# A change to a kernel

A Trainium2 kernel in Tile. Each change is traced through the code before it is run; then its result is given, and at the end why.

## The inputs

From the reference program:

~~~python
D_MODEL = 2048
BATCH = 1
SEQ = 256
DEPTH = 1
NORM_EPS = 1e-5
DILATED_CONFIGS = ((128, 1), (512, 4), (2048, 16))
N_ATTN_GROUPS = 3
ATTN_HEADS_PER_GROUP = 8
ATTN_HEAD_DIM = 128
ATTN_WIDTH = N_ATTN_GROUPS * ATTN_HEADS_PER_GROUP * ATTN_HEAD_DIM
ATTN_OUT_WIDTH = ATTN_HEADS_PER_GROUP * ATTN_HEAD_DIM
ATTN_BLOCK = 128
ROPE_DIMS = ATTN_HEAD_DIM // 4
ROPE_THETA = 500000.0
SSD_INNER = 2 * D_MODEL
SSD_HEAD_DIM = 64
SSD_HEADS = SSD_INNER // SSD_HEAD_DIM
SSD_GROUPS = 8
SSD_HEADS_PER_GROUP = SSD_HEADS // SSD_GROUPS
SSD_STATE = 128
SSD_CONV = 4
SSD_CHUNK = 128
SSD_CONV_CH = SSD_INNER + 2 * SSD_GROUPS * SSD_STATE
N_BRANCHES = 2
SPLIT_SIZES = (ATTN_WIDTH, ATTN_WIDTH, ATTN_WIDTH, ATTN_OUT_WIDTH, SSD_INNER, SSD_CONV_CH, SSD_HEADS, N_BRANCHES * D_MODEL)
D_IN_PROJ = sum(SPLIT_SIZES)
kernel_name = "hybrid_dilated_attn_ssd_gated_block"
_drawn_inputs = setup_inputs
def setup_inputs(seed: int = 0) -> dict:
    key = jax.random.key(seed)
    ks = jax.random.split(key, 16)
    f32 = jnp.float32
    x = jax.random.normal(ks[0], (BATCH, SEQ, D_MODEL), f32)
    positions = (jnp.arange(SEQ, dtype=jnp.int32)[None, :]
                 + jax.random.randint(ks[1], (BATCH, 1), 0, 4096, dtype=jnp.int32))
    norm_w = 1.0 + 0.02 * jax.random.normal(ks[2], (DEPTH, D_MODEL), f32)
    w_in = jax.random.normal(ks[3], (DEPTH, D_MODEL, D_IN_PROJ), f32) * D_MODEL ** -0.5
    conv_w = jax.random.normal(ks[4], (DEPTH, SSD_CONV, SSD_CONV_CH), f32) * SSD_CONV ** -0.5
    conv_b = 0.02 * jax.random.normal(ks[5], (DEPTH, SSD_CONV_CH), f32)
    dt0 = jnp.exp(jax.random.uniform(ks[6], (DEPTH, SSD_HEADS), f32, math.log(1e-3), math.log(1e-1)))
    dt_bias = dt0 + jnp.log(-jnp.expm1(-dt0))
    a_log = jnp.log(jax.random.uniform(ks[7], (DEPTH, SSD_HEADS), f32, 1.0, 16.0))
    d_skip = 1.0 + 0.02 * jax.random.normal(ks[8], (DEPTH, SSD_HEADS), f32)
    ssd_norm_w = 1.0 + 0.02 * jax.random.normal(ks[9], (DEPTH, SSD_INNER), f32)
    w_attn_br = jax.random.normal(ks[10], (DEPTH, ATTN_OUT_WIDTH, D_MODEL), f32) * ATTN_OUT_WIDTH ** -0.5
    w_ssd_br = jax.random.normal(ks[11], (DEPTH, SSD_INNER, D_MODEL), f32) * SSD_INNER ** -0.5
    gate_b = 0.02 * jax.random.normal(ks[12], (DEPTH, N_BRANCHES, D_MODEL), f32)
    w_out = jax.random.normal(ks[13], (DEPTH, D_MODEL, D_MODEL), f32) * D_MODEL ** -0.5
    final_norm_w = 1.0 + 0.02 * jax.random.normal(ks[14], (D_MODEL,), f32)
    return {"x": x, "positions": positions, "norm_w": norm_w, "w_in": w_in, "conv_w": conv_w,
            "conv_b": conv_b, "dt_bias": dt_bias, "a_log": a_log, "d_skip": d_skip,
            "ssd_norm_w": ssd_norm_w, "w_attn_br": w_attn_br, "w_ssd_br": w_ssd_br,
            "gate_b": gate_b, "w_out": w_out, "final_norm_w": final_norm_w}
def setup_inputs(seed=0):
    import zlib
    import numpy as np
    out = dict(_drawn_inputs(seed))
    spreads = {}
    factors = {'norm_w': 3.643,
     'conv_b': 15.256,
     'd_skip': 64.0,
     'ssd_norm_w': 28.891,
     'gate_b': 8.0,
     'final_norm_w': 7.75}
    for name, (base, spread) in spreads.items():
        noise = np.random.default_rng([zlib.crc32(name.encode()), seed]).standard_normal(out[name].shape)
        drawn = base * np.exp(spread * noise) if base else spread * noise
        out[name] = jnp.asarray(drawn.astype(out[name].dtype))
    for name, factor in factors.items():
        out[name] = (out[name] * factor).astype(out[name].dtype)
    return out
~~~

## The kernel

This version passes the check below.

~~~python
import math
from contextlib import ExitStack
import numpy as np
import concourse.bacc as bacc
import concourse.bass as bass
import concourse.tile as tile
from concourse import mybir
from concourse.bass_utils import run_bass_kernel_spmd
from concourse.masks import make_identity
from concourse._compat import with_exitstack
F32 = mybir.dt.float32
FR = mybir.dt.float32r
BF = mybir.dt.bfloat16
I32 = mybir.dt.int32
AF = mybir.ActivationFunctionType
OP = mybir.AluOpType
PSUM = bass.MemoryType.PSUM
P = 128
S = 256
DM = 2048
KT = DM // P
HEADS = 8
NG = 3
HD = 128
GROUPS = 8
GH = 8
SSD_HEADS = GROUPS * GH
ROT = 32
CONV = 4
EPS = 1e-5
SCALE = HD ** -0.5
NEG = -1e30
C1 = 6.28125
C2 = 1.93500518798828125e-3
C3 = 3.0133989639580249786376953125e-07
C4 = 2.0 * math.pi - C1 - C2 - C3
ROUND = 12582912.0
PI_LOW = 3.1415925
HALF = 2048.0
WARM = 14
@with_exitstack
def block_kernel(ctx: ExitStack, tc: tile.TileContext, a: dict, out: bass.AP):
    nc = tc.nc
    act, dve, pe, sp, pool = nc.scalar, nc.vector, nc.tensor, nc.sync, nc.gpsimd
    consts = ctx.enter_context(tc.tile_pool(name="consts", bufs=1))
    big = ctx.enter_context(tc.tile_pool(name="big", bufs=1))
    wts = ctx.enter_context(tc.tile_pool(name="wts", bufs=2))
    work = ctx.enter_context(tc.tile_pool(name="work", bufs=1))
    psum = ctx.enter_context(tc.tile_pool(name="psum", bufs=1, space=PSUM))
    cs_dram = nc.dram_tensor("cs_rows", (SSD_HEADS, S), F32, kind="Internal").ap()
    def ps(name, cols, bufs):
        return psum.tile([P, cols], F32, name=name, bufs=bufs)
    def ps_main():
        return ps("mm", 512, 4)
    def ps_tp():
        return ps("tp", 512, 2)
    def ps_o():
        return ps("po", 512, 1)
    def ps_sc():
        return ps("sc", 512, 1)
    def w_tile(name, cols, bufs):
        return work.tile([P, cols], F32, name=name, bufs=bufs)
    def g1():
        return w_tile("g1", 256, 5)
    def s1():
        return w_tile("s1", 256, 3)
    def small(name, eng=pool):
        t = consts.tile(list(a[name].shape), F32, name=name + "_sb")
        eng.dma_start(t, a[name])
        return t
    def every_row(dst, name, eng=pool):
        src = a[name]
        eng.dma_start(dst, bass.AP(tensor=src.tensor, offset=src.offset, ap=[[0, dst.shape[0]], [1, src.shape[1]]]))
    pending = []
    def step(n=2):
        for _ in range(n):
            if pending:
                try:
                    next(pending[0])
                except StopIteration:
                    pending.pop(0)
    def flush():
        while pending:
            step()
    def weights(src):
        cols = src.free_size()
        with tc.high_priority(offset=100000):
            raw = wts.tile([P, 1024], F32, name="raw", bufs=4)
            hi = wts.tile([P, 1024], FR, name="hi", bufs=4)
            lo = wts.tile([P, 1024], FR, name="lo", bufs=4)
            sp.dma_start(raw[:, :cols], src)
            act.copy(hi[:, :cols], raw[:, :cols])
            dve.tensor_sub(lo[:, :cols], raw[:, :cols], hi[:, :cols].bitcast(F32))
        return hi, lo
    def project(src, rhs, n=KT):
        step()
        pt = ps_main()
        for k in range(n):
            if k % 8 == 0:
                hi, lo = weights(src[:, k:k + 8].rearrange("p k c -> p (k c)"))
            w = slice(k % 8 * P, (k % 8 + 1) * P)
            pe.matmul(pt, hi[:, w], rhs[:, k].rearrange("p a t -> p (a t)"), start=k == 0, stop=False)
            pe.matmul(pt[:, :S], lo[:, w], rhs[:, k, 0], start=False, stop=k == n - 1)
        return pt
    def evac(dst, pt, scale=1.0, bias=None):
        tmp = g1()
        if bias is not None:
            act.activation(tmp, pt[:, S:], AF.Identity, bias=bias)
            dve.tensor_add(dst, pt[:, :S], tmp)
        elif scale != 1.0:
            act.mul(tmp, pt[:, S:], scale)
            dve.scalar_tensor_tensor(dst, pt[:, :S], scale, tmp, op0=OP.mult, op1=OP.add)
        else:
            act.copy(tmp, pt[:, S:])
            dve.tensor_add(dst, pt[:, :S], tmp)
    def silu_half(dst, half):
        th = g1()
        act.activation(th, half, AF.Tanh)
        dve.scalar_tensor_tensor(dst, th, 1.0, half, op0=OP.add, op1=OP.mult)
    def split(dst, src):
        act.copy(dst[:, 0], src)
        dve.tensor_sub(dst[:, 1], src, dst[:, 0].bitcast(F32))
    with tc.high_priority(offset=100000):
        nw = small("norm_w", sp)
    ones = consts.tile([P, P], F32, name="ones")
    dve.memset(ones, 1.0)
    ident = consts.tile([P, P], F32, name="ident")
    make_identity(nc, ident)
    warm = ps_main()
    for _ in range(WARM):
        pe.matmul(warm[:, :P], ones, ones, start=True, stop=True)
    xs = big.tile([P, KT, 2, S], FR, name="xs")
    xw = big.tile([P, KT, S], F32, name="xw", tag="ysum")
    xsq = big.tile([P, KT, S], F32, name="xsq", tag="oT")
    xu = big.tile([P, KT, 2, S], FR, name="xu", tag="ym")
    def load_x(i):
        k = slice(2 * i, 2 * i + 2)
        with tc.high_priority(offset=100000):
            sp.dma_start(xw[:, k], a["xT"][:, k])
        act.activation(xsq[:, k], xw[:, k], AF.Square)
        if i:
            pool.tensor_add(xsq[:, 0:2], xsq[:, 0:2], xsq[:, k])
        with tc.high_priority(offset=100000):
            for kk in range(2 * i, 2 * i + 2):
                dve.tensor_scalar(xw[:, kk], xw[:, kk], nw[:, kk:kk + 1], None, op0=OP.mult)
            act.copy(xu[:, k, 0], xw[:, k])
            dve.tensor_sub(xu[:, k, 1], xw[:, k], xu[:, k, 0].bitcast(F32))
    def rsqrt_mean(dst, total, n, tmp, tmp2):
        dve.tensor_scalar(tmp, total, 1.0 / n, EPS, op0=OP.mult, op1=OP.add)
        act.activation(tmp2, tmp, AF.Sqrt)
        dve.reciprocal(dst, tmp2)
        dve.tensor_mul(tmp2, dst, dst)
        dve.tensor_mul(tmp2, tmp2, tmp)
        dve.tensor_scalar(tmp2, tmp2, -0.5, 1.5, op0=OP.mult, op1=OP.add)
        dve.tensor_mul(dst, dst, tmp2)
    H = SSD_HEADS
    NV = NG * HD
    def apart(v):
        return v.rearrange("p (a h) -> p h a", h=2)
    def value_product(src, rhs, n, before=None):
        pv = [ps_main(), ps_main()]
        for kc in range(8):
            if before is not None:
                before(kc)
            hi, lo = weights(src[kc])
            for k in range(2):
                kk = kc * 2 + k
                w = slice(k * n, (k + 1) * n)
                x_hi, x_lo = apart(rhs[:, kk, 0]), apart(rhs[:, kk, 1])
                for t in range(2):
                    pe.matmul(pv[t][:, :n], x_hi[:, t], hi[:, w], start=kk == 0, stop=False)
                    pe.matmul(pv[t][:, :n], x_hi[:, t], lo[:, w], start=False, stop=False)
                    pe.matmul(pv[t][:, :n], x_lo[:, t], hi[:, w], start=False, stop=kk == KT - 1)
        return pv
    def values(pv, scale=1.0):
        v = w_tile("v", 2 * NV, 1).rearrange("p (t c) -> p t c", t=2)
        for t in range(2):
            act.mul(v[:, t], pv[t][:, :NV], scale if isinstance(scale, float) else scale[t])
        return v
    tok = consts.tile([P, 5, H], F32, name="tok")
    dt_b = consts.tile([P, H], F32, name="dt_b")
    every_row(dt_b, "dt_bias")
    a_neg = small("a_log")
    pv0 = value_product(a["w_v0"], xu, NV + H, before=load_x)
    pool.tensor_add(xsq[:, 0], xsq[:, 0], xsq[:, 1])
    tot = ps_o()
    for t in range(2):
        pe.matmul(tot[:, t:t + 1], apart(xsq[:, 0])[:, t], ones[:, :1], start=True, stop=True)
    rcol = work.tile([P, 6], F32, name="rcol")
    rsqrt_mean(rcol[:, 0:2], tot[:, 0:2], DM, rcol[:, 2:4], rcol[:, 4:6])
    rstd_ps = ps_tp()
    for t in range(2):
        pe.matmul(rstd_ps[:, t * P:(t + 1) * P], rcol[:, t:t + 1].to_broadcast([P, P]), ident, start=True, stop=True)
    rstd = w_tile("prev", 512, 1)[:, :S]
    act.copy(apart(rstd), rstd_ps[:, :S].rearrange("p (h a) -> p h a", h=2))
    def normalize():
        for i in range(4):
            k = slice(4 * i, 4 * i + 4)
            dve.tensor_mul(xw[:, k], xw[:, k], rstd[:, None, :].to_broadcast([P, 4, S]))
            act.copy(xs[:, k, 0], xw[:, k])
            dve.tensor_sub(xs[:, k, 1], xw[:, k], xs[:, k, 0].bitcast(F32))
            yield
    v0 = values(pv0, [rcol[:, 0:1], rcol[:, 1:2]])
    xv = w_tile("cb", S + P, 1)[:, :2 * H]
    for t in range(2):
        dve.scalar_tensor_tensor(xv[:, t * H:(t + 1) * H], pv0[t][:, NV:NV + H], rcol[:, t:t + 1], dt_b,
                                 op0=OP.mult, op1=OP.add)
    oT = big.tile([P, HEADS, 2, S], FR, name="oT", tag="oT")
    def step_sizes():
        scratch = w_tile("eight", GH * S, 1)
        e, r, s2, pol = (scratch[:, i * P:(i + 1) * P] for i in range(4))
        dve.scalar_tensor_tensor(e, xv, -1.0, xv, op0=OP.mult, op1=OP.max)
        act.activation(e, e, AF.Exp, scale=-1.0)
        dve.tensor_scalar(r, e, 2.0, None, op0=OP.add)
        dve.reciprocal(r, r)
        dve.tensor_mul(r, r, e)
        dve.tensor_mul(s2, r, r)
        dve.tensor_scalar(pol, s2, 2.0 / 15.0, None, op0=OP.mult)
        yield
        for n in (13, 11, 9, 7, 5, 3):
            dve.scalar_tensor_tensor(pol, pol, 2.0 / n, s2, op0=OP.add, op1=OP.mult)
        dve.scalar_tensor_tensor(pol, pol, 2.0, r, op0=OP.add, op1=OP.mult)
        dve.scalar_tensor_tensor(e, xv, 0.0, pol, op0=OP.max, op1=OP.add)
        act.activation(a_neg, a_neg, AF.Exp)
        dve.tensor_scalar(a_neg, a_neg, -1.0, None, op0=OP.mult)
        yield
        dp = ps_tp()
        for t in range(2):
            pe.transpose(dp[:H, t * P:(t + 1) * P], e[:, t * H:(t + 1) * H], ident)
        dt, cs, da, ex = (scratch[:H, 768 + i * S:768 + (i + 1) * S] for i in range(4))
        act.copy(apart(dt), dp[:H, :S].rearrange("p (h a) -> p h a", h=2))
        yield
        dve.tensor_scalar(da, dt, a_neg, None, op0=OP.mult)
        for c in range(2):
            ch = slice(c * P, (c + 1) * P)
            dve.tensor_tensor_scan(cs[:, ch], ones[:H], da[:, ch], 0.0, op0=OP.mult, op1=OP.add)
        pool.dma_start(cs_dram, cs)
        dve.tensor_scalar(ex[:, :P], cs[:, :P], -1.0, cs[:, P - 1:P], op0=OP.mult, op1=OP.add)
        yield
        t = ps_tp()
        for i, src in enumerate((dt[:, :P], dt[:, P:], cs[:, :P], cs[:, P:], ex[:, :P])):
            pe.transpose(t[:, i * H:(i + 1) * H], src, ident[:H, :H])
        act.copy(tok, t[:, :5 * H].rearrange("p (i h) -> p i h", h=H))
        yield
    def room(name):
        return consts.tile(list(a[name].shape), F32, name=name + "_sb")
    freq, sign, tri, conv_w, conv_b, d_col, ssd_nw, gate_b = late = [
        room(n) for n in ("inv_freq", "sign", "tri", "conv_w", "conv_b", "d_col", "ssd_norm_w", "gate_b")]
    mask = consts.tile([P, 2 * 512], BF, name="mask")
    def after_start(t):
        pool.tensor_copy(t, rcol[:, 0:1])
    def constants():
        mask_f = w_tile("cme", GH * P, 1)
        for t in (conv_w[:, 0, 0:1], conv_b[:, 0:1], mask_f[:, 0:1]):
            after_start(t)
        for t, n in zip(late, ("inv_freq", "sign", "tri", "conv_w", "conv_b", "d_col", "ssd_norm_w", "gate_b")):
            pool.dma_start(t, a[n])
        pool.dma_start(mask_f, a["mask"])
        yield
        act.mul(conv_w, conv_w, 0.5)
        act.mul(conv_b, conv_b, 0.5)
        act.copy(mask, mask_f)
        yield
    cosb = consts.tile([ROT, S], F32, name="cosb")
    sinb = consts.tile([ROT, S], F32, name="sinb")
    def angles():
        pi = work.tile([ROT, S], I32, name="pos_i", tag="za")
        every_row(pi, "pos")
        ang, n, nh = (s1()[:ROT] for _ in range(3))
        dve.tensor_copy(ang, pi)
        dve.tensor_scalar(ang, ang, freq, None, op0=OP.mult)
        dve.tensor_scalar(n, ang, 1.0 / (2.0 * math.pi), ROUND, op0=OP.mult, op1=OP.add)
        dve.tensor_scalar(n, n, ROUND, None, op0=OP.subtract)
        dve.tensor_scalar(nh, n, 1.0 / HALF, ROUND, op0=OP.mult, op1=OP.add)
        dve.tensor_scalar(nh, nh, ROUND, HALF, op0=OP.subtract, op1=OP.mult)
        dve.tensor_sub(n, n, nh)
        yield
        for c in (C1, C2, C3, C4):
            dve.scalar_tensor_tensor(ang, nh, -c, ang, op0=OP.mult, op1=OP.add)
            dve.scalar_tensor_tensor(ang, n, -c, ang, op0=OP.mult, op1=OP.add)
        dve.tensor_scalar(ang, ang, PI_LOW, -PI_LOW, op0=OP.min, op1=OP.max)
        act.activation(sinb, ang, AF.Sin)
        act.activation(cosb, ang, AF.Sin, scale=0.5)
        dve.tensor_scalar(sinb, sinb, sign, None, op0=OP.mult)
        dve.tensor_mul(cosb, cosb, cosb)
        dve.tensor_scalar(cosb, cosb, -2.0, 1.0, op0=OP.mult, op1=OP.add)
        yield
    sq_sum = consts.tile([P, S], F32, name="sq_sum")
    def ssd_stream(g):
        xbc = w_tile("six", 6 * S, 2).rearrange("p (i t) -> p i t", t=S)
        for i in range(6):
            ct = g * 4 + i if i < 4 else 32 + (i - 4) * GROUPS + g
            pt = project(a["w_xbc"][ct], xs)
            xc = work.tile([P, S + CONV - 1], F32, name="xc", bufs=2)
            dve.memset(xc[:, :CONV - 1], 0.0)
            evac(xc[:, CONV - 1:], pt)
            acc = g1()
            act.activation(acc, xc[:, CONV - 1:], AF.Identity, bias=conv_b[:, ct:ct + 1],
                           scale=conv_w[:, ct, CONV - 1:CONV])
            for j in range(CONV - 1):
                dve.scalar_tensor_tensor(acc, xc[:, j:j + S], conv_w[:, ct, j:j + 1], acc,
                                         op0=OP.mult, op1=OP.add)
            silu_half(xbc[:, i], acc)
        flush()
        zs = w_tile("four", 4 * S, 1).rearrange("p (i t) -> p i t", t=S)
        for i in range(4):
            pt = project(a["w_z"][8 + g * 4 + i], xs)
            zh = g1()
            evac(zh, pt, scale=0.5)
            silu_half(zs[:, i], zh)
        return xbc, zs
    def ssd_side(g, xbc, zs):
        hs = slice(g * GH, (g + 1) * GH)
        b, c = xbc[:, 4], xbc[:, 5]
        csb = w_tile("eight", GH * S, 1).rearrange("p (j t) -> p j t", t=S)
        pool.dma_start(csb, bass.AP(tensor=cs_dram.tensor, offset=cs_dram.offset + g * GH * S,
                                    ap=[[0, P], [S, GH], [1, S]]))
        cb_ps = ps_o()
        pe.matmul(cb_ps[:, :S], b[:, :P], c, start=True, stop=True)
        pe.matmul(cb_ps[:, S:S + P], b[:, P:], c[:, P:], start=True, stop=True)
        cb = w_tile("cb", S + P, 1)
        dve.tensor_mul(cb[:, :P], cb_ps[:, :P], tri)
        dve.tensor_mul(cb[:, S:], cb_ps[:, S:S + P], tri)
        act.copy(cb[:, P:S], cb_ps[:, P:S])
        yield
        xdt = w_tile("xdt", 2 * 512, 1).rearrange("p (c f) -> p c f", c=2)
        heads = lambda v: v.rearrange("p (j e) -> p j e", e=64)
        for ch in range(2):
            t = ps_tp()
            for i in range(4):
                pe.transpose(t[:, i * P:(i + 1) * P], xbc[:, i, ch * P:(ch + 1) * P], ident)
            dve.tensor_mul(heads(xdt[:, ch]), heads(t), tok[:, ch, hs, None].to_broadcast([P, GH, 64]))
            yield
        m1 = w_tile("cme", GH * P, 1).rearrange("p (j l) -> p j l", l=P)
        for dst, src, col, lo in ((m1, csb[:, :, P:], 3, S), (csb[:, :, :P], csb[:, :, :P], 2, 0),
                                  (csb[:, :, P:], csb[:, :, P:], 4, P)):
            for j in range(GH):
                bias = tok[:, col, g * GH + j:g * GH + j + 1]
                if col == 4:
                    act.activation(dst[:, j], src[:, j], AF.Exp, bias=bias)
                else:
                    act.activation(dst[:, j], src[:, j], AF.Relu, bias=bias, scale=-1.0)
            if col != 4:
                act.activation(dst, dst, AF.Exp, scale=-1.0)
            dve.tensor_mul(dst, dst, cb[:, None, lo:lo + P].to_broadcast([P, GH, P]))
            yield
        for i in range(4):
            y = ps_o() if i % 2 else ps_sc()
            for h in range(2):
                j = 2 * i + h
                e = slice(j * 64, (j + 1) * 64)
                rows = slice(h * 64, (h + 1) * 64)
                pe.matmul(y[rows, :S], xdt[:, 0, e], csb[:, j], start=True, stop=False)
                pe.matmul(y[rows, P:S], xdt[:, 1, e], m1[:, j], start=False, stop=True)
            ct = g * 4 + i
            yz = s1()
            dve.scalar_tensor_tensor(yz, xbc[:, i], d_col[:, ct:ct + 1], y[:, :S], op0=OP.mult, op1=OP.add)
            dve.tensor_mul(yz, yz, zs[:, i])
            if ct == 0:
                act.activation(sq_sum, yz, AF.Square)
            else:
                q = s1()
                act.activation(q, yz, AF.Square)
                dve.tensor_add(sq_sum, sq_sum, q)
            dst = ym[:, ct % KT]
            act.mul(dst[:, 0], yz, ssd_nw[:, ct:ct + 1])
            dve.scalar_tensor_tensor(dst[:, 1], yz, ssd_nw[:, ct:ct + 1], dst[:, 0].bitcast(F32),
                                     op0=OP.mult, op1=OP.subtract)
            yield
    swap = [(i + ROT // 2) % ROT for i in range(ROT)]
    def head_stream(h):
        src = xs if h else xu
        qk = w_tile("six", 6 * S, 2).rearrange("p (i t) -> p i t", t=S)
        for g in range(NG):
            for i, base in ((g, 0), (NG + g, NG * HEADS)):
                pt = project(a["w_qk"][base + g * HEADS + h], src)
                dst = qk[:, i].rearrange("p (h a) -> p h a", h=2)
                tmp = g1()
                act.copy(tmp, pt[:, S:])
                if h:
                    dve.tensor_add(dst, apart(pt[:, :S]), apart(tmp))
                else:
                    dve.tensor_add(tmp, pt[:, :S], tmp)
                    dve.tensor_mul(dst, apart(tmp), apart(rstd))
        flush()
        zh = g1()
        evac(zh, project(a["w_z"][h], src), scale=0.5)
        if h == 0:
            dve.tensor_mul(zh, zh, rstd)
        za = w_tile("za", S, 1)
        silu_half(za, zh)
        v = v0 if h == 0 else values(value_product(a["w_v"][h - 1], xs, NV))
        return qk, za, v
    def head_side(h, qk, za, v):
        both = w_tile("eight", GH * S, 1)
        sw = both[:ROT, :6 * S].rearrange("p (i t) -> p i t", t=S)
        rot = qk[:ROT]
        dve.stream_shuffle(sw, rot, swap)
        dve.tensor_mul(sw, sw, sinb[:, None, :].to_broadcast([ROT, 6, S]))
        dve.tensor_mul(rot, rot, cosb[:, None, :].to_broadcast([ROT, 6, S]))
        dve.tensor_add(rot, rot, sw)
        yield
        probs = w_tile("cme", 2 * 512, 1)
        pT = w_tile("xdt", 2 * 512, 1)
        o = ps_o()
        for t in range(2):
            tk = slice(t * P, (t + 1) * P)
            sc = ps_sc()
            pe.matmul(sc[:, :S], qk[:, 0, tk], qk[:, NG], start=True, stop=True)
            for g in (1, 2):
                pe.matmul(sc[:, (g + 1) * P:(g + 2) * P], qk[:, g, tk], qk[:, NG + g, tk], start=True, stop=True)
            p = probs[:, t * 512:(t + 1) * 512]
            st = work.tile([P, 4], F32, name="st", bufs=2)
            dve.tensor_tensor_reduce(p, sc, mask[:, t * 512:(t + 1) * 512], -SCALE, 3e38, op0=OP.add, op1=OP.min,
                                     accum_out=st[:, 0:1])
            act.activation(p, p, AF.Exp, bias=st[:, 0:1], scale=-1.0, accum_out=st[:, 1:2])
            dve.reciprocal(st[:, 2:3], st[:, 1:2])
            dve.tensor_scalar(p, p, st[:, 2:3], None, op0=OP.mult)
            yield
            tp = ps_tp()
            for i in range(4):
                pe.transpose(tp[:, i * P:(i + 1) * P], p[:, i * P:(i + 1) * P], ident)
            pt = pT[:, t * 512:(t + 1) * 512]
            act.copy(pt, tp)
            yield
        for t in range(2):
            for i, (kt, g) in enumerate(((0, 0), (1, 0), (t, 1), (t, 2))):
                pe.matmul(o[:, t * P:(t + 1) * P], v[:, kt, g * HD:(g + 1) * HD],
                          pT[:, t * 512 + i * P:t * 512 + (i + 1) * P], start=i == 0, stop=i == 3)
        oz = s1()
        dve.tensor_mul(apart(oz), o[:, :S].rearrange("p (h a) -> p h a", h=2), apart(za))
        split(oT[:, h], oz)
        yield
    def ssd_project(half):
        for m in range(KT):
            pt = project(a["w_ssd"][half, m], ym)
            tmp = g1()
            act.copy(tmp, pt[:, S:])
            if half:
                dve.tensor_add(ysum[:, m], ysum[:, m], tmp)
                dve.tensor_add(ysum[:, m], ysum[:, m], pt[:, :S])
            else:
                dve.tensor_add(ysum[:, m], pt[:, :S], tmp)
    def run_ssd(g):
        pending.append(ssd_side(g, *ssd_stream(g)))
    def run_head(h):
        pending.append(head_side(h, *head_stream(h)))
    pending += [normalize(), constants(), step_sizes(), angles()]
    run_head(0)
    ysum = big.tile([P, KT, S], F32, name="ysum", tag="ysum")
    ym = big.tile([P, KT, 2, S], FR, name="ym", tag="ym")
    for g in range(4):
        run_ssd(g)
    for h in range(1, 4):
        run_head(h)
    ssd_project(0)
    flush()
    for g in range(4, 8):
        run_ssd(g)
    for h in range(4, 8):
        run_head(h)
    flush()
    rs = consts.tile([P, S], F32, name="rs")
    tot2 = ps_o()
    pe.matmul(tot2[:, :S], ones, sq_sum, start=True, stop=True)
    rsqrt_mean(rs, tot2[:, :S], 2 * DM, g1(), g1())
    ssd_project(1)
    for m in range(KT):
        th = []
        for br in range(2):
            i = br * KT + m
            lg = g1()
            evac(lg, project(a["w_gate"][i], xs), bias=gate_b[:, i:i + 1])
            act.activation(lg, lg, AF.Tanh, scale=0.5)
            th.append(lg)
        ya = g1()
        evac(ya, project(a["w_attn"][m], oT, HEADS))
        dve.scalar_tensor_tensor(ya, th[0], 1.0, ya, op0=OP.add, op1=OP.mult)
        ys = ysum[:, m]
        dve.tensor_mul(ys, ys, rs)
        dve.scalar_tensor_tensor(ys, th[1], 1.0, ys, op0=OP.add, op1=OP.mult)
        dve.tensor_add(ya, ya, ys)
        act.mul(ym[:, m, 0], ya, 0.5)
        dve.scalar_tensor_tensor(ym[:, m, 1], ya, 0.5, ym[:, m, 0].bitcast(F32), op0=OP.mult, op1=OP.subtract)
    fw = w_tile("eight", DM, 1)
    every_row(fw, "final_norm_w")
    hres = big.tile([P, 2, DM], F32, name="hres", tag="ysum")
    ss = consts.tile([P, 2, 10], F32, name="ss")
    NB = 5
    edges = [0, 512, 1024, 1536, 1792, 2048]
    def out_block(nb, t, pt, xres):
        cols = slice(edges[nb], edges[nb + 1])
        n = cols.stop - cols.start
        dve.tensor_add(hres[:, t, cols], pt[:, :n], xres[:, t, :n])
        sqt = w_tile("prev", 512, 1)
        act.activation(sqt[:, :n], hres[:, t, cols], AF.Square, accum_out=ss[:, t, nb:nb + 1])
        dve.tensor_mul(hres[:, t, cols], hres[:, t, cols], fw[:, cols])
    def out_norm(t):
        rsqrt_mean(ss[:, t, 6:7], ss[:, t, 5:6], DM, ss[:, t, 7:8], ss[:, t, 8:9])
        for i in range(4):
            cols = slice(i * 512, (i + 1) * 512)
            if i % 2:
                act.mul(hres[:, t, cols], hres[:, t, cols], ss[:, t, 6:7])
            else:
                dve.tensor_scalar(hres[:, t, cols], hres[:, t, cols], ss[:, t, 6:7], None, op0=OP.mult)
            sp.dma_start(out[t * P:(t + 1) * P, cols], hres[:, t, cols])
    def residual(nb):
        n = edges[nb + 1] - edges[nb]
        xres = w_tile("cme", 4 * S, 1).rearrange("p (t c) -> p t c", t=2)
        pool.dma_start(xres[:, :, :n], a["x"].rearrange("(t p) d -> p t d", p=P)[:, :, edges[nb]:edges[nb + 1]])
        return xres
    for nb in range(NB - 1):
        n = edges[nb + 1] - edges[nb]
        xres = residual(nb)
        po = [ps_main(), ps_main()]
        per = 1024 // n
        for kk in range(KT):
            if kk % per == 0:
                hi, lo = weights(a[f"w_out{nb}"][kk // per])
            w = slice(kk % per * n, (kk % per + 1) * n)
            for t in range(2):
                tk = slice(t * P, (t + 1) * P)
                pe.matmul(po[t][:, :n], ym[:, kk, 0, tk], hi[:, w], start=kk == 0, stop=False)
                pe.matmul(po[t][:, :n], ym[:, kk, 0, tk], lo[:, w], start=False, stop=False)
                pe.matmul(po[t][:, :n], ym[:, kk, 1, tk], hi[:, w], start=False, stop=kk == KT - 1)
        for t in range(2):
            out_block(nb, t, po[t], xres)
    nb = NB - 1
    n = edges[nb + 1] - edges[nb]
    xres = residual(nb)
    wl = big.tile([P, 2, KT, n], FR, name="wl", tag="xs")
    for i in range(4):
        raw = wts.tile([P, 1024], F32, name="raw", bufs=4)
        sp.dma_start(raw, a[f"w_out{nb}"][i])
        k = slice(4 * i, 4 * i + 4)
        r3 = raw.rearrange("p (k c) -> p k c", k=4)
        act.copy(wl[:, 0, k], r3)
        dve.tensor_sub(wl[:, 1, k], r3, wl[:, 0, k].bitcast(F32))
    for t in range(2):
        tk = slice(t * P, (t + 1) * P)
        pt = ps_main()
        for kk in range(KT):
            pe.matmul(pt[:, :n], ym[:, kk, 0, tk], wl[:, 0, kk], start=kk == 0, stop=False)
            pe.matmul(pt[:, :n], ym[:, kk, 0, tk], wl[:, 1, kk], start=False, stop=False)
            pe.matmul(pt[:, :n], ym[:, kk, 1, tk], wl[:, 0, kk], start=False, stop=kk == KT - 1)
        out_block(nb, t, pt, xres)
        dve.tensor_reduce(ss[:, t, 5:6], ss[:, t, :NB], axis=mybir.AxisListType.X, op=OP.add)
        out_norm(t)
def layouts(x, positions, norm_w, w_in, conv_w, conv_b, dt_bias, a_log, d_skip, ssd_norm_w,
            w_attn_br, w_ssd_br, gate_b, w_out, final_norm_w):
    c = np.ascontiguousarray
    x, w = np.asarray(x)[0], np.asarray(w_in)[0]
    def blocks(cols):
        return c(cols.reshape(KT, P, -1, P).transpose(2, 1, 0, 3))
    sizes = (3072, 3072, 3072, 1024, 4096, 6144, SSD_HEADS, 2 * DM)
    q0, k0, v0, za0, zs0, xbc0, dt0, g0 = np.cumsum((0,) + sizes[:-1]).tolist()
    wv = w[:, v0:za0].reshape(8, 2, P, NG, HEADS, HD).transpose(4, 0, 2, 1, 3, 5).reshape(HEADS, 8, P, 2, NG * HD)
    wdt = w[:, dt0:g0].reshape(8, 2, P, SSD_HEADS).transpose(0, 2, 1, 3)
    def per_channel(v):
        return c(np.asarray(v).reshape(-1, P).T)
    key = np.arange(P)
    order = np.arange(S).reshape(-1, 2).T.reshape(-1)
    def mask(half):
        t = order[half * P:(half + 1) * P]
        d = t[:, None] - order[None, :]
        e = t[:, None] - t[None, :]
        rows = [np.where((d >= 0) & (d <= 128), 0.0, NEG)]
        rows += [np.where((e >= 0) & (e % dil == 0), 0.0, NEG) for dil in (4, 16)]
        return np.concatenate(rows, 1).astype(np.float32)
    half = ROT // 2
    freq = (500000.0 ** (-np.arange(half) / half)).astype(np.float32)
    wo = np.asarray(w_out)[0]
    edges = [0, 512, 1024, 1536, 1792, 2048]
    blocks_out = {}
    for i in range(5):
        n = edges[i + 1] - edges[i]
        blocks_out[f"w_out{i}"] = c(wo[:, edges[i]:edges[i + 1]].reshape(-1, 1024 // n, P, n).transpose(0, 2, 1, 3)
                                    .reshape(-1, P, 1024))
    return {
        **blocks_out,
        "xT": c(x.T.reshape(KT, P, S).transpose(1, 0, 2)),
        "x": c(x),
        "pos": c(np.asarray(positions).reshape(1, S)[:, order]),
        "norm_w": per_channel(np.asarray(norm_w)[0]),
        "w_qk": blocks(w[:, q0:v0]),
        "w_v0": c(np.concatenate([wv[0], wdt], -1).reshape(8, P, -1)),
        "w_v": c(wv[1:].reshape(HEADS - 1, 8, P, -1)),
        "w_z": blocks(w[:, za0:xbc0]),
        "w_xbc": blocks(w[:, xbc0:dt0]),
        "w_gate": blocks(w[:, g0:]),
        "conv_w": c(np.asarray(conv_w)[0].reshape(CONV, -1, P).transpose(2, 1, 0)),
        "conv_b": per_channel(np.asarray(conv_b)[0]),
        "dt_bias": np.asarray(dt_bias).reshape(1, -1),
        "a_log": np.asarray(a_log).reshape(-1, 1),
        "d_col": per_channel(np.repeat(np.asarray(d_skip)[0], 64)),
        "ssd_norm_w": per_channel(np.asarray(ssd_norm_w)[0]),
        "w_attn": c(np.asarray(w_attn_br)[0].reshape(HEADS, P, KT, P).transpose(2, 1, 0, 3)),
        "w_ssd": c(np.asarray(w_ssd_br)[0].reshape(2, KT, P, KT, P).transpose(0, 3, 2, 1, 4)),
        "gate_b": per_channel(np.asarray(gate_b)[0]),
        "final_norm_w": np.asarray(final_norm_w).reshape(1, DM),
        "tri": (key[None, :] >= key[:, None]).astype(np.float32),
        "mask": np.concatenate([mask(0), mask(1)], 1),
        "inv_freq": np.concatenate([freq, freq])[:, None].astype(np.float32),
        "sign": np.repeat(np.array([-1.0, 1.0], np.float32), half)[:, None],
    }
def build(arrays):
    nc = bacc.Bacc("TRN2", target_bir_lowering=False, num_devices=1)
    a = {n: nc.dram_tensor(n, v.shape, mybir.dt.from_np(v.dtype), kind="ExternalInput").ap()
         for n, v in arrays.items()}
    out = nc.dram_tensor("out", (S, DM), F32, kind="ExternalOutput").ap()
    with tile.TileContext(nc) as tc:
        block_kernel(tc, a, out)
    return nc
def kernel(**inputs):
    arrays = layouts(**inputs)
    nc = build(arrays)
    r = run_bass_kernel_spmd(nc, [arrays], core_ids=[0])
    return np.asarray(r.results[0]["out"]).reshape(1, S, DM)
~~~

## The check

Each version is built for the chip and then run in the instruction-level simulator with its race detector on. The run must end, and the outputs must be finite and agree with the reference within bounds. A version can fail by a data race, a semaphore race, a deadlock, NaN or inf, wrong values, a read of memory that it has not written, or a refusal by the build. The simulator fills memory that was never written with NaN and refuses most reads of bytes that still belong to an earlier tile. Tile gives a tile its slot at its first write; tiles of one tag take their slots in the order in which the code first writes them, while other ready work may be reordered; a deadlock over slots is found when the kernel is built.

## Change 1, to the kernel above

~~~diff
--- before.py
+++ after.py
@@ -188,12 +188,15 @@
         pe.matmul(tot[:, t:t + 1], apart(xsq[:, 0])[:, t], ones[:, :1], start=True, stop=True)
     rcol = work.tile([P, 6], F32, name="rcol")
     rsqrt_mean(rcol[:, 0:2], tot[:, 0:2], DM, rcol[:, 2:4], rcol[:, 4:6])
-    rstd_ps = ps_tp()
-    for t in range(2):
-        pe.matmul(rstd_ps[:, t * P:(t + 1) * P], rcol[:, t:t + 1].to_broadcast([P, P]), ident, start=True, stop=True)
     rstd = w_tile("prev", 512, 1)[:, :S]
-    act.copy(apart(rstd), rstd_ps[:, :S].rearrange("p (h a) -> p h a", h=2))
+    def rstd_rows():
+        t = ps_tp()
+        for i in range(2):
+            pe.matmul(t[:, i * P:(i + 1) * P], rcol[:, i:i + 1].to_broadcast([P, P]), ident, start=True, stop=True)
+        act.copy(apart(rstd), t[:, :S].rearrange("p (h a) -> p h a", h=2))
     def normalize():
+        yield
+        yield
         for i in range(4):
             k = slice(4 * i, 4 * i + 4)
             dve.tensor_mul(xw[:, k], xw[:, k], rstd[:, None, :].to_broadcast([P, 4, S]))
@@ -224,6 +227,7 @@
         act.activation(a_neg, a_neg, AF.Exp)
         dve.tensor_scalar(a_neg, a_neg, -1.0, None, op0=OP.mult)
         yield
+        yield
         dp = ps_tp()
         for t in range(2):
             pe.transpose(dp[:H, t * P:(t + 1) * P], e[:, t * H:(t + 1) * H], ident)
@@ -236,6 +240,8 @@
             dve.tensor_tensor_scan(cs[:, ch], ones[:H], da[:, ch], 0.0, op0=OP.mult, op1=OP.add)
         pool.dma_start(cs_dram, cs)
         dve.tensor_scalar(ex[:, :P], cs[:, :P], -1.0, cs[:, P - 1:P], op0=OP.mult, op1=OP.add)
+        yield
+        yield
         yield
         t = ps_tp()
         for i, src in enumerate((dt[:, :P], dt[:, P:], cs[:, :P], cs[:, P:], ex[:, :P])):
@@ -301,7 +307,8 @@
                 dve.scalar_tensor_tensor(acc, xc[:, j:j + S], conv_w[:, ct, j:j + 1], acc,
                                          op0=OP.mult, op1=OP.add)
             silu_half(xbc[:, i], acc)
-        flush()
+        if g:
+            flush()
         zs = w_tile("four", 4 * S, 1).rearrange("p (i t) -> p i t", t=S)
         for i in range(4):
             pt = project(a["w_z"][8 + g * 4 + i], xs)
@@ -374,6 +381,8 @@
         for g in range(NG):
             for i, base in ((g, 0), (NG + g, NG * HEADS)):
                 pt = project(a["w_qk"][base + g * HEADS + h], src)
+                if h == 0 and i == 0:
+                    rstd_rows()
                 dst = qk[:, i].rearrange("p (h a) -> p h a", h=2)
                 tmp = g1()
                 act.copy(tmp, pt[:, S:])
@@ -399,7 +408,8 @@
         dve.tensor_mul(sw, sw, sinb[:, None, :].to_broadcast([ROT, 6, S]))
         dve.tensor_mul(rot, rot, cosb[:, None, :].to_broadcast([ROT, 6, S]))
         dve.tensor_add(rot, rot, sw)
-        yield
+        for _ in range(4):
+            yield
         probs = w_tile("cme", 2 * 512, 1)
         pT = w_tile("xdt", 2 * 512, 1)
         o = ps_o()
@@ -417,12 +427,16 @@
             dve.reciprocal(st[:, 2:3], st[:, 1:2])
             dve.tensor_scalar(p, p, st[:, 2:3], None, op0=OP.mult)
             yield
+            yield
+        for t in range(2):
+            p = probs[:, t * 512:(t + 1) * 512]
             tp = ps_tp()
             for i in range(4):
                 pe.transpose(tp[:, i * P:(i + 1) * P], p[:, i * P:(i + 1) * P], ident)
             pt = pT[:, t * 512:(t + 1) * 512]
             act.copy(pt, tp)
             yield
+        yield
         for t in range(2):
             for i, (kt, g) in enumerate(((0, 0), (1, 0), (t, 1), (t, 2))):
                 pe.matmul(o[:, t * P:(t + 1) * P], v[:, kt, g * HD:(g + 1) * HD],
@@ -445,8 +459,9 @@
         pending.append(ssd_side(g, *ssd_stream(g)))
     def run_head(h):
         pending.append(head_side(h, *head_stream(h)))
-    pending += [normalize(), constants(), step_sizes(), angles()]
+    pending += [normalize(), constants(), angles()]
     run_head(0)
+    pending.append(step_sizes())
     ysum = big.tile([P, KT, S], F32, name="ysum", tag="ysum")
     ym = big.tile([P, KT, 2, S], FR, name="ym", tag="ym")
     for g in range(4):
~~~

### Trace

1. The hunks, in the diff's order.
 - `rstd_ps` (tag "tp") and its copy move from straight-line code into `rstd_rows()`; `rstd` is still the "prev" tile.
 - `normalize()` gains two leading empty yields.
 - `step_sizes()` gains one yield before `dp` and two before the `tok` transposes; it touches "eight", "cb", "tp", `cs_dram` and `tok`.
 - `ssd_stream` flushes only if `g` is non-zero.
 - `head_stream` calls `rstd_rows()` after its first project when `h == 0 and i == 0`.
 - `head_side` has four yields after the rotation, a second yield per softmax trip, the transposes in their own loop, and one more yield. Tags: "eight", "cme", "xdt", "tp", "sc", "po", "st", "s1".
 - `step_sizes()` leaves the initial pending list and is appended after `run_head(0)`.

2. Is `rstd` read before it is written? Pending starts as [normalize, constants, angles]. The first project of head 0 begins with `step()`, n=2: next 1 stops at the first empty yield and next 2 at the second. No `rstd` access is traced. Then `rstd_rows()` runs, writing `apart(rstd)`, which covers all 256 columns (2 halves of 128). The second project's step makes next 3, the first `dve.tensor_mul(xw[:, k], xw[:, k], rstd...)`. The first `dve.tensor_mul(dst, apart(tmp), apart(rstd))` is later in the same trip as `rstd_rows()`. The write is traced ahead of every read, with exactly no spare next. Closed by the two added yields.

3. Does `rstd_rows()` run once? `i` takes 0, 3, 1, 4, 2, 5, so `i == 0` holds once, in head 0 only. Its operands, `rcol[:, i:i + 1].to_broadcast([P, P])` and `ident`, are the same SBUF operands as before; the output goes to PSUM and ScalarE evacuates it, which the Trainium skill allows. `rcol` is a single tile with no later tile of its tag. The "tp" bank is released after the ScalarE copy. The two matmuls, both with start=True, share a bank: the second clears the bank's bits but not its data, so columns 0 to 127 survive, as the skill's PSUM page states for `first_mm`. Nothing accumulates there afterwards.

4. Do normalize, constants and angles finish in time? Normalize has 6 yields and a stop, 7 nexts. Constants has 2 yields and a stop, 3. Six projects give 12 nexts: 7 + 3 + 2, so both angle pieces are traced, and `flush()` pops the rest. Angles reads `freq` after constants has traced its DMA. "za" holds `pos_i` before `za` is written after the flush. `xs` is complete before the first `project(..., xs)` in `ssd_stream(0)`, and `xu` is used by head 0 regardless. Closes.

5. Where does `step_sizes` now run? After `run_head(0)`, pending is [head_side(0), step_sizes]. Head_side has 4 + 4 + 2 + 1 + 1 = 12 yields and a stop: 13 nexts. Step_sizes yields after `pol` (1), after `a_neg` (2), the added one (3), after `dt` (4), three after `ex` (5, 6, 7), after `tok` (8), then stops: 9 nexts. `ssd_stream(0)` has ten projects, 20 nexts, with no flush. So 13 finish head_side(0) and 7 advance step_sizes up to the yield before `tok`. Then ssd_side(0) is appended behind it.

6. Can ssd_side(0) read `tok` or `cs_dram` too early? `step` takes only `pending[0]`. The first step of `ssd_stream(1)` makes next 8 (the five transposes and `act.copy(tok, ...)`) and next 9 (the pop). The second project's step is the first to enter ssd_side(0), where `csb` is loaded from `cs_dram`. The write `pool.dma_start(cs_dram, cs)` came at next 5 of step_sizes. The skill states that DMAs on one queue are not ordered by issue, so a completion wait is needed; Tile draws that from the traced write-then-read of the DRAM tensor, and that trace order is preserved. `tok` is likewise an earlier write on the trace. Nothing between uses `tok`: `ssd_stream` reads `conv_w`, `conv_b` and projections only.

7. Tag "eight", one slot: formerly scratch then `both`; now `both` (head 0), scratch, `csb`. `both`'s last read is `dve.tensor_add(rot, rot, sw)` in the first next of head_side(0). Scratch is first written at its 14th pending next, and its last reads are the `tok` transposes, before `csb`. No overlap of two tiles and no tile waits on work behind its successor. Closes.

8. Tag "cb": `xv` is written before head 0 and last read at `dve.scalar_tensor_tensor(e, xv, 0.0, pol, ...)` in step_sizes next 2. Head_side never uses "cb". The next tile is `cb` in ssd_side(0). The delay keeps `xv` live longer but nobody else asks for the slot. Closes.

9. What does the missing flush at g=0 let overlap? "six" has two slots: `qk` of head 0, then `xbc` of group 0, both alive. `xbc` of group 1 needs the slot of `qk`; head_side(0) is wholly traced by then, at next 13 of 20. "four": `zs(0)` is the first such tile; `zs(1)` comes after the flush at g=1, when ssd_side(0) is finished. In `ssd_stream(1)` the 12 nexts are 2 + 10, and ssd_side's 10 yields (1 + 2 + 3 + 4) are all reached. "v" and "za" are next written by head 1, long after. Closes.

10. The rearranged head_side. Each trip writes its own half of `probs`: columns 0–511, then 512–1023. The second loop rebinds `p` to the same halves, so transposes read what the softmax wrote. `pT` halves are filled before the o matmuls. `st` has two slots and is finished per trip. "sc" has one bank: trip 1's matmuls must wait for trip 0's `tensor_tensor_reduce`, the only reader, traced earlier and independent of trip 1. "tp" has two banks, with the ScalarE copy releasing each. `o` is first written by the final matmuls and read by `oz`; the previous "po" tile was `tot`, or an earlier `y`, already finished. The four-way accumulation groups in `o` run one after another per t, unchanged. Closes.

11. Later heads and halves. Head h+1 offers 12 nexts then `flush()`, so the 13 of head_side(h) finish before `za` and `v` are rewritten. `ssd_project(0)` reads `ym` after ssd_side(3) was drained by head 1; head_side(3), pending there, writes only `oT`. Groups 4 to 7 flush, and a final `flush()` drains head 7. Big tiles: `xw` ends in normalize before `ysum`; `xu` ends in head 0 before `ym` is written in ssd_side(0); `xsq` ends before `oT`. All hold.

12. PE queue cycles: does a step_sizes transpose wait on something behind it? `dp` needs `e` from VectorE, which needs the slot of `both`, released by earlier VectorE work. The `tok` transposes need the scan, then `ex`. Nothing they need follows them in the trace. The extra yields only move work later.

13. No tile, operand kind or formula is new, so space and values are unchanged. The riskiest accesses are the first `rstd` read by normalize, closed by its two empty yields, and `tok`/`cs_dram` in ssd_side(0), closed by the queue order of `pending`. The forecast is that the version passes.

Verdict before the run: it passes the check (chance of passing: 94 in 100).

### Result

The version passed the check.

## Why change 1 passed

A near version read memory that it had not written, or went out of bounds:

~~~text
RuntimeError: Attempt to read data for sbuf tensor inv_freq_sb_324 (id: 45) accessed memory that's uninitialized
~~~

From that version to this one:

~~~diff
--- before.py
+++ after.py
@@ -460,5 +460,5 @@
     def run_head(h):
         pending.append(head_side(h, *head_stream(h)))
-    pending += [normalize(), angles(), constants()]
+    pending += [normalize(), constants(), angles()]
     run_head(0)
     pending.append(step_sizes())
~~~

The place closest to breaking is `pending += [normalize(), constants(), angles()]`. This order, with `step` taking only `pending[0]`, is the rule, and it comes from the code: `angles()` reads `freq` in `dve.tensor_scalar(ang, ang, freq, ...)`, and only `constants()` fills it, in `pool.dma_start(t, a[n])`. Six head-0 projects give 12 nexts: `normalize()` takes 7, `constants()` 3, `angles()` 2. The DMA into `freq` is therefore traced ahead of its first read, and Tile orders the pair.

The near version differs in this line alone, with `angles()` ahead of `constants()`. There nexts 8 to 10 belong to `angles()` and the DMA comes only at next 11, so the multiply is traced before any write. The message names `inv_freq_sb` as uninitialized, which is that tile; `sign`, read later in `angles()`, had the same fault by the code.

The other narrow spot, `rstd`, holds because two empty yields use up the first project's two nexts. `normalize()` first reads it in the second project's `step`, after `rstd_rows()` has run. Moving `step_sizes()` behind head 0 keeps `tok` and `cs_dram` written before `ssd_side(0)`, which is appended after it.

On a chip. No chip run of this version is shown, and a pass in the simulator leaves that open.

The trace in hindsight. The forecast was right. Step 4 closed the risk that the near version ran into, though in one sentence, and step 13 left it out of the riskiest accesses. Steps 2, 5 and 6 recount correctly: 13 + 7 = 20 nexts, then `tok` at next 8.

Step 10 is false in "the previous "po" tile was `tot`, or an earlier `y`": for heads 2, 3, 5, 6 and 7 it is the preceding head's `o`, whose reader `oz` is already traced. Step 11 is false in "writes only `oT`": `head_side(3)` also writes `rot`, `sw`, `probs`, `pT`, `st` and `oz`; none of these is read by `ssd_project(0)`. Neither changes the outcome. The pass settles the slot and queue doubts of steps 7 to 12 for the simulator.

To carry over. When generators drained from one queue are reordered, list for each tile which generator writes it and which reads it, and count the nexts to confirm that the write is traced first.
